# A change to a kernel

A Trainium2 kernel in raw Bass. Each change is traced through the code before it is run; then its result is given, and at the end why.

## The inputs

From the reference program:

~~~python
D_MODEL = 1024
BATCH = 1
SEQ = 512
DEPTH = 2
CHUNK = 64
HEAD_DIM = 64
A_HEADS = 8
A_KV_HEADS = 2
A_GROUP = A_HEADS // A_KV_HEADS
A_WINDOW = 128
A_WIN_CHUNKS = A_WINDOW // CHUNK
A_Q = A_HEADS * HEAD_DIM
A_KV = A_KV_HEADS * HEAD_DIM
B_HEADS = 8
B_HEAD_SIZE = 64
B_DIM = B_HEADS * B_HEAD_SIZE
R_DECAY = 64
R_ICLR = 64
R_VRES = 32
R_GATE = 128
B_GN_EPS = 64e-5
B_IN = 3 * B_DIM + R_DECAY + R_ICLR + R_GATE
EVEN_IN = A_Q + 2 * A_KV + B_IN
EVEN_OUT = A_Q + B_DIM
C_HEADS = 8
C_QK_DIM = 64
C_V_DIM = 2 * C_QK_DIM
C_DIM = C_HEADS * C_V_DIM
C_QK_COLS = C_HEADS * 2 * C_QK_DIM
ODD_IN = 2 * C_QK_COLS + C_DIM
SUBLN_EPS = 1e-5
Q_BLOCK = 128
D_FF = 2816
CONV_W = 3
LN_EPS = 1e-5
DEEPNORM_ALPHA = (2.0 * DEPTH) ** 0.25
DEEPNORM_BETA = (8.0 * DEPTH) ** -0.25
N_EVEN = (DEPTH + 1) // 2
N_ODD = DEPTH // 2
NEG_INF = -1e30
kernel_name = 'hybrid_swa_rwkv7_diffattn_encoder'
~~~

The reference program's inputs, by name, type and shape:

~~~text
x: float32 [1, 512, 1024]
ln_g: float32 [2, 2, 1024]
ln_b: float32 [2, 2, 1024]
ev_w_in: float32 [1, 1024, 2560]
ev_sinks: float32 [1, 8]
ev_mu: float32 [1, 1792]
ev_w0: float32 [1, 512]
ev_w2: float32 [1, 64, 512]
ev_a0: float32 [1, 512]
ev_a2: float32 [1, 64, 512]
ev_g2: float32 [1, 128, 512]
ev_k_k: float32 [1, 512]
ev_k_a: float32 [1, 512]
ev_r_k: float32 [1, 8, 64]
ev_gn_g: float32 [1, 512]
ev_gn_b: float32 [1, 512]
ev_v0: float32 [0, 512]
ev_v1: float32 [0, 512, 32]
ev_v2: float32 [0, 32, 512]
ev_w_out: float32 [1, 1024, 1024]
od_w_in: float32 [1, 1024, 3072]
od_lam: float32 [1, 4, 64]
od_subln_g: float32 [1, 128]
od_w_out: float32 [1, 1024, 1024]
ffn_w_up: float32 [2, 1024, 5632]
ffn_conv_w: float32 [2, 3, 5632]
ffn_conv_b: float32 [2, 5632]
ffn_w_down: float32 [2, 2816, 1024]
~~~

## The kernel

This version passes the check below. Parts that the changes do not touch are left out, as marked.

~~~python
import math
from contextlib import ExitStack
import concourse.bass as bass
from concourse import mybir
ALU = mybir.AluOpType
ACT = mybir.ActivationFunctionType
F32 = mybir.dt.float32
F32R = mybir.dt.float32r
I32 = mybir.dt.int32
U8 = mybir.dt.uint8
AX_X = mybir.AxisListType.X
P = 128
SEQ = 512
NT = SEQ // P
D = 1024
KT = D // P
DEPTH = 2
HD = 64
HEADS = 8
# ... lines 20 to 24 left out
EVEN_IN = B0 + 3 * B_DIM + 256
MU_TILES = (EVEN_IN - B0) // P
C_QK = 1024
F = 2816
FT = F // P
ALPHA = (2.0 * DEPTH) ** 0.25
LN_EPS = 1e-5
GN_EPS = 64e-5
SUBLN_EPS = 1e-5
LAM_INIT = 0.8 - 0.6 * math.exp(-0.3)
# ... lines 35 to 37 left out
SLAB = 2048
COLS = SLAB // KT
ROWS = SLAB // D
W_IN0 = 0
W_OUT0 = W_IN0 + EVEN_IN // COLS
W_UP0 = W_OUT0 + KT // ROWS
W_DN0 = W_UP0 + FT
W_IN1 = W_DN0 + FT // ROWS
W_OUT1 = W_IN1 + 3 * C_QK // COLS
W_UP1 = W_OUT1 + KT // ROWS
W_DN1 = W_UP1 + FT
W_END = W_DN1 + FT // ROWS
# ... lines 50 to 52 left out
N_CHAN = 30
N_CONV = 4 * 2 * FT
CONV_HALF = N_CONV // 2
# ... lines 56 to 70 left out
                now.append((kind, (t - lag) // 4))
        steps.append(now)
    return steps
# ... lines 74 to 79 stand in the diff
    with ExitStack() as ctx:
        def sb(name, shape, dt=F32, where=ctx):
            return where.enter_context(nc.sbuf_tensor(name, shape, dt))
        def sem(name):
            return ctx.enter_context(nc.semaphore(name))
        bank_pair = [ctx.enter_context(nc.psum_tensor(f"bank_pair{i}", [P, 2, 512], F32)) for i in range(4)]
        bank = [bank_pair[i // 2][:, i % 2, :] for i in range(8)]
        x_tok = sb("x_tok", [P, NT, D])
        w_raw = sb("w_raw", [P, 2, SLAB])
        w_hi = sb("w_hi", [P, 2, SLAB], F32R)
        w_lo = sb("w_lo", [P, 2, SLAB], F32R)
        ident = sb("ident", [P, P])
# ... lines 92 to 96 left out
        chan = sb("chan", [P, N_CHAN])
        one_minus = sb("one_minus", [P, N_CHAN])
        conv = sb("conv", [P, DEPTH, N_CONV])
# ... lines 100 to 104 left out
        sub_g = sb("sub_g", [P, 1])
        half_neg = sb("half_neg", [P, HEADS])
        w0_row = sb("w0_row", [1, B_DIM])
        ones_row = sb("ones_row", [1, P])
        small = sb("small", [P, 160])
        with ExitStack() as xs:
            xt_hi = sb("xt_hi", [P, KT, SEQ], F32R, xs)
            xt_lo = sb("xt_lo", [P, KT, SEQ], F32R, xs)
        tok = sb("tok", [P, 4, NT, B_DIM])
        A_TOK, B_TOK, K_TOK, V_TOK = range(4)
        with ExitStack() as m0:
# ... lines 116 to 127 left out
            with ExitStack() as u:
                prow = sb("prow", [P, 5, P], F32, u)
# ... lines 130 to 165 left out
        with ExitStack() as m2:
# ... lines 167 to 170 left out
            yt1 = sb("yt1", [P, KT, SEQ], F32, m2)
# ... lines 172 to 181 left out
        rs = y_tok[0:HEADS, :]
        neg_max = small[:, 0:4].rearrange("p (b m) -> p b m", b=2)
        den = small[:, 4:8].rearrange("p (b m) -> p b m", b=2)
# ... lines 185 to 191 stand in the diff
        gn_v = small[:, 76:84]
        cn = small[:, 84:100].rearrange("p (j n) -> p j n", j=4)
        zsc = small[:, 100:112].rearrange("p (j n) -> p j n", j=4)
# ... lines 195 to 201 stand in the diff
        w_landed = [sem(f"w_landed{i}") for i in range(2)]
        hi_done = sem("hi_done")
        lo_done = sem("lo_done")
        half_slab = sem("half_slab")
        consts_pool = sem("consts_pool")
        consts_dve = sem("consts_dve")
# ... lines 208 to 210 left out
        xt_l = sem("xt_l")
        mixed = sem("mixed")
        tile0_free = sem("tile0_free")
# ... lines 214 to 242 left out
        yt_done = sem("yt_done")
        act_split_h = sem("act_split_h")
# ... lines 245 to 251 stand in the diff
        conv_d = sem("conv_d")
        silu_a = sem("silu_a")
        tile1_a = sem("tile1_a"); tile1_d = sem("tile1_d")
        dve_at = sem("dve_at")
# ... lines 256 to 263 left out
        def w_cols(t, n):
            return t[:, slot(n), :].rearrange("p (k c) -> p k c", k=KT)
        def w_pair(t, n):
            return t[:, slot(n), :].rearrange("p (u k c) -> p u k c", u=2, k=KT)
        def w_rows(t, n):
            return t[:, slot(n), :].rearrange("p (r c) -> p r c", r=ROWS)
        block = ctx.enter_context(nc.Block())
        @block.sync
        def _(sp):
            def load(n, first, dst, src, at=0):
                sp.dma_start(dst, src).then_inc(w_landed[slot(first)], 16)
            def raw_free(n, late=True):
                if late:
                    sp.wait_ge(lo_done, n - 1)
# ... lines 278 to 283 left out
            def rows_slab(base, w, n0, i, s):
                n = base + n0 + s
                sp.wait_ge(lo_done, n - 1 + 2 * i)
# ... lines 287 to 292 left out
            def up(base, w):
                wv = w.rearrange("(k p) c -> p k c", p=P)
                with sp.Fori(0, FT // 2) as i:
                    for s in range(2):
                        sp.wait_ge(lo_done, base + s - 1 + 2 * i)
                        for u in range(2):
                            sp.dma_start(w_pair(w_raw, base + s)[:, u], wv[:, :, bass.ds(i * 2 * P + s * P + u * F, P)]) \
                                .then_inc(w_landed[slot(base + s)], 16)
# ... lines 301 to 309 left out
            with sp.Fori(0, (W_OUT1 - W_IN1) // 2) as i:
                for s in range(2):
                    sp.wait_ge(lo_done, W_IN1 + s - 1 + 2 * i)
                    for h in range(2):
                        sp.dma_start(w_cols(w_raw, W_IN1 + s)[:, 4 * h:4 * h + 4, :],
                                     in1[:, 4 * h:4 * h + 4, bass.ds(i * 2 * COLS + s * COLS, COLS)]) \
                            .then_inc(w_landed[slot(W_IN1 + s)], 16)
            out_rows(W_OUT1, od_w_out[0])
            up(W_UP1, ffn_w_up[1])
            down(W_DN1, ffn_w_down[1])
            for n in range(NT):
                sp.wait_ge(ln_x, 3 * NT + n + 1)
                sp.dma_start(out[0, n * P:(n + 1) * P, :], x_tok[:, n, :]).then_inc(stored, 16)
            sp.wait_ge(stored, 16 * NT)
        @block.gpsimd
        def _(pool):
            at = [0]
            def link(ins):
                at[0] += 1
                ins.then_inc(pool_at, 1)
                pool.wait_ge(pool_at, at[0])
            def split(n, i=0):
                pool.wait_ge(hi_done, n + 1 + 2 * i)
                pool.tensor_tensor(w_lo[:, slot(n), :], w_raw[:, slot(n), :], w_hi[:, slot(n), :].bitcast(F32),
# ... lines 334 to 346 stand in the diff
            pool.memset(pairsel[:], 0.0).then_inc(pool_at, 1)
            at[0] = 4
            pool.wait_ge(pool_at, 4)
            pool.affine_select(out=ident[:], in_=ident[:], compare_op=ALU.not_equal, fill=1.0, base=0,
                               pattern=[[-1, P]], channel_multiplier=1).then_inc(consts_pool, 1)
            pool.iota(iota_i[:, 0, :], [[-1, 4 * P]], base=3 * P, channel_multiplier=1).then_inc(consts_pool, 1)
            pool.iota(iota_i[:, 1, 0:P], [[1, P]], base=0, channel_multiplier=-1).then_inc(consts_pool, 1)
            pool.iota(iota_i[:, 2, 0:P], [[1, P]], base=0, channel_multiplier=0).then_inc(consts_pool, 1)
            pool.iota(iota_i[:, 3, 0:P], [[0, P]], base=0, channel_multiplier=1).then_inc(consts_pool, 1)
            link(pool.affine_select(out=headsel[:], in_=headsel[:], compare_op=ALU.is_ge, fill=0.0, base=0,
                                    pattern=[[P, B_TILES], [-HD, HEADS]], channel_multiplier=1))
            pool.affine_select(out=headsel[:], in_=headsel[:], compare_op=ALU.is_ge, fill=0.0, base=HD - 1,
                               pattern=[[-P, B_TILES], [HD, HEADS]], channel_multiplier=-1).then_inc(consts_pool, 1)
            link(pool.affine_select(out=headsel_t[:], in_=headsel_t[:], compare_op=ALU.is_ge, fill=0.0, base=0,
                                    pattern=[[P, B_TILES], [1, P]], channel_multiplier=-HD))
            pool.affine_select(out=headsel_t[:], in_=headsel_t[:], compare_op=ALU.is_ge, fill=0.0, base=HD - 1,
# ... lines 363 to 366 left out
            pool.memset(half_neg[:], -0.5).then_inc(consts_pool, 1)
# ... lines 368 to 370 left out
            for n in range(W_UP0):
                split(n)
                if n == W_OUT0 + 1:
# ... lines 374 to 377 left out
                    for c in range(NT):
# ... lines 379 to 381 left out
                        pool.tensor_tensor(gn_v, gn_v, half_neg[:], ALU.pow).then_inc(gn_pool, 1)
# ... lines 383 to 385 left out
                        link(pool.tensor_tensor(y_tok[:], y_tok[:], gn_gb[:, 0, :], ALU.mult))
                        link(pool.tensor_tensor(y_tok[:], y_tok[:], gn_gb[:, 1, :], ALU.add))
# ... lines 388 to 400 stand in the diff
            split(W_OUT1)
            split(W_OUT1 + 1)
# ... lines 403 to 411 stand in the diff
            split(W_END - 1)
            norm_round(3)
        @block.scalar
        def _(act):
            at = [0]
            def link(ins):
                at[0] += 1
                ins.then_inc(act_at, 1)
                act.wait_ge(act_at, at[0])
            def split(n, i=0, first=False):
                act.wait_ge(w_landed[slot(n)], 32 * (n // 2 + 1) + 32 * i)
# ... lines 423 to 434 stand in the diff
            def attention(items, banks, tiles, s_max, s_exp, s_t, s_tout, scores, probs, negs, dens, pt, sink, target, scale):
                for now in attention_steps(items):
                    for kind, i in now:
                        if kind == "S":
                            act.wait_ge(s_max, i + 1)
                            width = tiles(i)
                            for m in range(2):
                                ins = act.activation(probs(i, m, width), scores(i, m, width), ACT.Exp,
                                                     bias=negs(i)[:, m:m + 1], accum_out=dens(i)[:, m:m + 1])
# ... lines 444 to 447 left out
                        elif kind in "TY":
# ... lines 449 to 454 left out
                            else:
# ... lines 456 to 458 left out
                                else:
                                    act.activation(target(i), src, ACT.Copy, scale=scale).then_inc(s_tout, 1)
            act.nop().then_inc(tile1_a, 4)
            for n in range(NT):
                act.dma_start(x_tok[:, n, :], x[0, n * P:(n + 1) * P, :]).then_inc(x_in[n], 16)
            rows = [(0, R_MU, ev_mu[0].rearrange("(t p) -> t p", p=P)),
# ... lines 465 to 468 left out
                    (0, N_CHAN, od_subln_g)]
            for k, r0, src in rows:
                act.dma_start(prow[r0:r0 + src.shape[0], k, :], src).then_inc(par_rows, 16)
            n_rows = len(rows)
            for l in range(DEPTH):
                src = ffn_conv_w[l].rearrange("w (t p) -> (w t) p", p=P)
                act.dma_start(prow[0:CONV_HALF, 1 + 2 * l, :], src[0:CONV_HALF]).then_inc(par_rows, 16)
                act.dma_start(prow[0:3 * 2 * FT - CONV_HALF, 2 + 2 * l, :], src[CONV_HALF:3 * 2 * FT]).then_inc(par_rows, 16)
                act.dma_start(prow[3 * 2 * FT - CONV_HALF:CONV_HALF, 2 + 2 * l, :],
# ... lines 478 to 484 left out
            act.dma_start(lam_in[:], od_lam[0].partition_broadcast(P)).then_inc(par_rows, 16)
            n_rows += 6
# ... lines 487 to 494 stand in the diff
            def mix_target(t):
                if t == 0:
# ... lines 497 to 503 left out
            act.wait_ge(consts_dve, 3)
            for s in range(W_OUT0):
                for c in range(2):
                    t = 2 * s + c
                    if t < MIX_COUNT:
                        act.wait_ge(half_slab, t + 1)
                        r = mix_row(t)
                        act.activation(mix_target(t), bank[t % 4][:], ACT.Copy, scale=one_minus[:, r:r + 1]).then_inc(mixed, 1)
                split(s + 2)
                if s == 1:
                    act.wait_ge(tile0_free, 4 + 2)
# ... lines 515 to 529 left out
            for j in range(B_TILES):
                act.wait_ge(centred, 3 * j + 3)
                act.activation(eneg[:, j], epos[:, j, :, 1:P + 1], ACT.Exp, scale=-1.0).then_inc(act_at, 1)
                at[0] += 1
                act.wait_ge(act_at, at[0])
# ... lines 535 to 541 left out
            def rw_step(n, step, h):
# ... lines 543 to 547 left out
                elif step[0] == "P":
                    dst, src = pp[:, h], bank[4 * h + 1][:].rearrange("p (a c) -> p a c", a=4)
                elif step == "HG":
# ... lines 551 to 563 left out
                    if step == "P6" and n > 0:
                        gn_transposed(n - 1)
            gn_transposed(NT - 1)
# ... lines 567 to 575 stand in the diff
                with act.Fori(0, FT // 2) as i:
                    for s in range(2):
                        for u, buf in enumerate((cu, cg)):
                            act.wait_ge(half_slab, 2 * (base + s) + u + 1 + 4 * i)
                            act.wait_ge(conv_d, layer * 5 * FT + 5 * s + 5 + 10 * i)
                            act.activation(buf[:, s, :], bank[2 * s + u][:], ACT.Identity,
                                           bias=cw[:, 3, u, bass.ds(2 * i + s, 1)],
                                           scale=cw[:, 2, u, bass.ds(2 * i + s, 1)]).then_inc(conv_a, 1)
                        split(base + 2 + s, i)
                        act.wait_ge(conv_d, 10 + layer * 5 * FT + 5 * s + 4 + 10 * i)
                        act.activation(cg[:, s, :], cg[:, s, :], ACT.Silu).then_inc(silu_a, 1)
                n_down = FT // ROWS - (2 if last else 0)
# ... lines 588 to 597 stand in the diff
                    split(W_IN1 + 2 + s, i)
            with act.Fori(0, 2) as i:
                for s in range(2):
                    for c in range(2):
                        act.wait_ge(half_slab, 2 * W_IN1 + 8 + 2 * s + c + 1 + 4 * i)
                        act.activation(kc[:, bass.ds(4 * i + 2 * s + c, 1), :].rearrange("p o t -> p (o t)"),
                                       bank[2 * s + c][:], ACT.Copy).then_inc(tile1_a, 1)
                    split(W_IN1 + 6 + s, i)
            with act.Fori(0, 2) as i:
                for s in range(2):
                    split(W_IN1 + 10 + s, i)
            attention(C_ITEMS, C_BANKS, lambda i: P * (i // 8 + 1), c_max, c_exp, c_t, c_tout,
                      lambda i, m, w: bank[(i % 2) * 2 + m][:, 0:w], lambda i, m, w: sc[:, i % 2, m, 0:w],
                      lambda i: neg_max[:, i % 2, :],
# ... lines 612 to 620 stand in the diff
                pe.matmul(psum, hi, rhi, start=start, stop=False)
                pe.matmul(psum, hi, rlo, start=False, stop=False)
                return pe.matmul(psum, lo, rhi, start=False, stop=stop)
            def x_transposed(r):
                for n in range(NT):
                    if r == 0:
                        pe.wait_ge(x_in[n], 16)
                    else:
                        pe.wait_ge(ln_x, (r - 1) * NT + n + 1)
                    for h in range(2):
                        for k in range(4):
# ... lines 632 to 638 stand in the diff
                    ins = three(psum, hi[:, k, c * P:(c + 1) * P], lo[:, k, c * P:(c + 1) * P], xt_hi[:, k, :],
                                xt_lo[:, k, :], k == 0, k == KT - 1)
# ... lines 641 to 657 stand in the diff
            def attention(items, banks, tiles, s_s, s_read, per, bias, s_p, s_t, s_tout, s_v, s_yout, s_y, score, probs, value, y):
                for now in attention_steps(items):
                    for kind, i in now:
                        nb = tiles(i) if kind in "STV" else 4
                        if kind == "S":
                            if i >= 2:
                                pe.wait_ge(s_read, per * (i - 1))
                            for m in range(2):
                                q, k = score(i, m)
                                ins = pe.matmul(bank[(i % 2) * 2 + m][:, 0:nb * P], q, k, start=True, stop=bias is None)
                            if bias is not None:
                                for m in range(2):
                                    ins = pe.matmul(bank[(i % 2) * 2 + m][:, 0:nb * P], *bias(i), start=False, stop=True)
                            ins.then_inc(s_s, 1)
                        elif kind in "TY":
# ... lines 673 to 677 left out
                            for b, blk in enumerate(blocks):
                                ins = pe.transpose(bank[4 + use % 2][:, b * P:(b + 1) * P], blk, ident[:])
                            ins.then_inc(s_t, 1)
                        elif kind == "V":
                            pe.wait_ge(s_tout, banks[("T", i)] + 1)
                            if i % 4 == 0 and i >= 8:
                                pe.wait_ge(s_yout, i // 4 - 1)
                            for dst, terms in value(i):
                                for b, (p, v) in enumerate(terms):
# ... lines 687 to 701 stand in the diff
                        t = 2 * s + c
                        pe.wait_ge(tile0_free, t + 1 + 4 * i)
                        column_tile(s, c, bank[t][:])
            pe.wait_ge(tile0_free, 24)
            for n in range(NT):
                ins = pe.transpose(bank[0][:, n * P:(n + 1) * P], va_ch[:, n * P:(n + 1) * P], ident[:])
            ins.then_inc(va_ps, 1)
            pe.wait_ge(va_out, 1)
            def a_score(i, m):
                n, j = i // 4, i % 4
                lo = max(n - 1, 0) * P
                return (qa[m * HD:(m + 1) * HD, j, n * P:(n + 1) * P],
                        kdup[m * HD:(m + 1) * HD, j // 2, lo:(n + 1) * P])
# ... lines 715 to 835 left out
            def gn_transposes(n):
                pe.wait_ge(gn_pool, 3 * (n + 1))
                for j in range(B_TILES):
                    ins = pe.transpose(bank[3][:, j * P:(j + 1) * P], y_tok[:, j * P:(j + 1) * P], ident[:])
# ... lines 840 to 848 left out
                pe.matmul(bank[4 + j][:], g2[:, j * P:(j + 1) * P], gate_in[:], start=True, stop=True).then_inc(gate_ps, 1)
            gn_transposes(NT - 1)
            pe.wait_ge(gated, B_TILES)
# ... lines 852 to 859 stand in the diff
                            pe.wait_ge(conv_d, layer * 5 * FT + 5 * s + 3 + u + 10 * i)
                            for k in range(KT):
# ... lines 862 to 867 stand in the diff
                with pe.Fori(0, (FT // ROWS - 3) // 2) as i:
                    for s in range(2):
                        row_tiles(dn + 1 + s, i, act_hi, act_lo, False, False, f0 + ROWS * (1 + s))
                for s in (FT // ROWS - 2, FT // ROWS - 1):
# ... lines 872 to 879 stand in the diff
                            t = 2 * s + c
                            if part == 0:
                                pe.wait_ge(tile1_d, t + 1 + 4 * i)
                            elif t == 0:
                                pe.wait_ge(tile1_d, 12)
# ... lines 885 to 887 left out
                            column_tile(W_IN1 + s, c, bank[t][:])
            with pe.Fori(0, 2) as i:
                for s in range(2):
                    n = W_IN1 + 8 + s
                    pe.wait_ge(lo_done, n + 1 + 2 * i)
                    pe.wait_ge(tile1_d, 10 + 2 * s + 4 * i)
                    hi, lo = w_cols(w_hi, n), w_cols(w_lo, n)
                    for t in range(NT):
                        dst = bank[4 + 2 * s + t // 2][:, (t % 2) * COLS:(t % 2 + 1) * COLS]
                        for k in range(KT):
                            th, tl = xt_hi[:, k, t * P:(t + 1) * P], xt_lo[:, k, t * P:(t + 1) * P]
# ... lines 899 to 901 left out
                        if t % 2:
                            ins.then_inc(half_slab, 1)
            pe.wait_ge(tile1_d, 20)
# ... lines 905 to 917 left out
            out_projection(W_OUT1, yt_hi1, yt_lo1, KT + FT)
            x_transposed(3)
            mlp(W_UP1, 1, 2 * KT + FT)
        @block.vector
        def _(dve):
            at = [0]
            def link(ins):
# ... lines 925 to 961 stand in the diff
                dve.tensor_copy(hi[:, s, :], src).then_inc(act_split_h, 1)
                dve.wait_ge(act_split_h, f + 1 + 2 * i)
                dve.tensor_tensor(lo[:, s, :], src, hi[:, s, :].bitcast(F32), ALU.subtract).then_inc(act_split, 1)
            def attention(items, scores, dist, s_s, s_bias, s_max, s_exp, prev, sink, slope, s_v, finish_item, finish_group):
                for now in attention_steps(items):
                    for kind, i in now:
                        if kind == "S":
                            dve.wait_ge(s_s, i + 1)
                            if sink:
                                if i >= 3:
                                    dve.wait_ge(prev, transposed_banks(items)[("T", i - 3)] + 1)
                                for m in range(2):
                                    o, d, b = scores(i, m)
                                    dve.scalar_tensor_tensor(out=o, in0=d, scalar=-SLOPES[slope(i, m)], in1=b,
                                                             op0=ALU.mult, op1=ALU.add).then_inc(s_bias, 1)
# ... lines 977 to 996 left out
            dve.nop().then_inc(tile0_free, 4)
            dve.nop().then_inc(conv_d, 10)
            dve.nop().then_inc(tile1_d, 4)
# ... lines 1000 to 1012 left out
            link(dve.tensor_tensor(mask_t[:, 0, :], iota_i[:, 2, 0:P], iota_i[:, 3, 0:P], ALU.bitwise_xor))
            for k in range(LEVELS + 1):
# ... lines 1015 to 1025 stand in the diff
            dve.wait_ge(squashed, 1)
# ... lines 1027 to 1033 stand in the diff
                if t == 1:
                    return gate_in[:]
                j, which = (t - 2) % 4, (t - 2) // 4
# ... lines 1037 to 1039 left out
            for t in range(MIX_COUNT):
                dve.wait_ge(mixed, t + 1)
                o, r = mix_target(t), mix_row(t)
                dve.scalar_tensor_tensor(out=o[:, 1:SEQ], in0=bank[t % 4][:, 0:SEQ - 1], scalar=chan[:, r:r + 1],
                                         in1=o[:, 1:SEQ], op0=ALU.mult, op1=ALU.add).then_inc(tile0_free, 1)
            for t in range(MIX_COUNT, MIX_COUNT + 4):
                dve.wait_ge(half_slab, t + 1)
                dve.tensor_scalar(qa[:, t - MIX_COUNT, :], bank[t % 4][:], HD ** -0.5, None, ALU.mult).then_inc(tile0_free, 1)
            dve.wait_ge(half_slab, 19)
# ... lines 1049 to 1051 left out
            ins.then_inc(tile0_free, 1)
            dve.wait_ge(half_slab, 20)
            dve.tensor_copy(va_ch[:], bank[3][:]).then_inc(tile0_free, 1)
# ... lines 1055 to 1078 left out
            for j in range(B_TILES):
# ... lines 1080 to 1084 left out
                dve.tensor_tensor(epos[:, j, :, 1:P + 1], ls, cn[:, j, :].unsqueeze(2).to_broadcast([P, NT, P]),
                                  ALU.subtract).then_inc(centred, 1)
            dve.tensor_tensor(zsc, cn[:, :, 0:NT - 1], cn[:, :, 1:NT], ALU.add).then_inc(centred, 1)
# ... lines 1088 to 1156 left out
            def group_norm(n, part):
# ... lines 1158 to 1166 left out
                elif part == 1:
                    dve.wait_ge(gn_pool, 3 * n + 1)
                    link(dve.tensor_reduce(gn_v, s8, AX_X, ALU.add))
                    dve.tensor_scalar(gn_v, gn_v, 1.0 / HD, GN_EPS, ALU.mult, ALU.add).then_inc(gn_dve, 1)
# ... lines 1171 to 1189 left out
            def out_projection(base, yt, hi, lo, f0):
                dve.wait_ge(gated, B_TILES) if f0 == 0 else None
                for f in range(KT):
                    row_tile(yt[:, f, :], hi, lo, f0 + f, 0, f % 2, 2 * base + f - 1 if f >= 2 else None)
            def mlp(base, layer, f0):
                cw = conv[:, layer, :].rearrange("p (w u f) -> p w u f", w=4, u=2)
                with dve.Fori(0, FT // 2) as i:
                    for s in range(2):
                        done = 10 + layer * 5 * FT + 5 * s
                        for w, back in ((1, 1), (0, 2)):
                            for u, buf in enumerate((cu, cg)):
                                if w == 1:
                                    dve.wait_ge(conv_a, layer * 2 * FT + 2 * s + u + 1 + 4 * i)
                                else:
                                    dve.wait_ge(conv_d, done + u + 1 + 10 * i)
                                dve.scalar_tensor_tensor(out=buf[:, s, back:SEQ], in0=bank[2 * s + u][:, 0:SEQ - back],
                                                         scalar=cw[:, w, u, bass.ds(2 * i + s, 1)], in1=buf[:, s, back:SEQ],
                                                         op0=ALU.mult, op1=ALU.add).then_inc(conv_d, 1)
                        dve.wait_ge(silu_a, layer * FT + s + 1 + 2 * i)
                        dve.tensor_tensor(act_t[:, bass.ds(2 * i + s, 1), :].rearrange("p o t -> p (o t)"), cu[:, s, :],
                                          cg[:, s, :], ALU.mult).then_inc(conv_d, 1)
                for f in range(2):
                    dve.wait_ge(conv_d, 10 + (layer + 1) * 5 * FT)
                    row_tile(act_t[:, f, :], act_hi, act_lo, f0 + f, 0, f, None)
                with dve.Fori(0, FT // 2 - 1) as i:
                    for s in range(2):
                        src = act_t[:, bass.ds(2 * i + 2 + s, 1), :].rearrange("p o t -> p (o t)")
# ... lines 1217 to 1226 stand in the diff
                    dve.tensor_scalar(qc[:, bass.ds(4 * i + t, 1), :].rearrange("p o t -> p (o t)"), bank[t][:],
                                      HD ** -0.5, None, ALU.mult).then_inc(tile1_d, 1)
            with dve.Fori(0, 2) as i:
                for s in range(2):
                    for u in range(2):
                        dve.wait_ge(half_slab, 2 * W_IN1 + 16 + 2 * s + u + 1 + 4 * i)
                        dve.tensor_copy(vc[:, 2 * u:2 * u + 2, bass.ds(2 * COLS * i + COLS * s, COLS)],
                                        bank[4 + 2 * s + u][:].rearrange("p (n c) -> p n c", n=2)).then_inc(tile1_d, 1)
            for h in range(HEADS):
                ins = dve.tensor_scalar(slope_id[:, h, :], ident[:], -SLOPES[h], None, ALU.mult)
# ... lines 1237 to 1239 left out
            def c_item(i):
# ... lines 1241 to 1246 left out
                dve.scalar_tensor_tensor(out=pc[:, i % 2, 0:w], in0=sc[:, i % 2, 0, 0:w], scalar=den[:, i % 2, 0:1],
                                         in1=sc[:, i % 2, 1, 0:w], op0=ALU.mult, op1=ALU.add).then_inc(c_p, 1)
            def c_group(g):
# ... lines 1250 to 1256 left out
                dve.tensor_reduce(rms, ysq[:].rearrange("p (h c) -> p h c", h=4), AX_X, ALU.add).then_inc(c_sq, 1)
                dve.wait_ge(c_sq, 3 * g + 2)
                dve.tensor_scalar(rms, rms, 1.0 / P, SUBLN_EPS, ALU.mult, ALU.add).then_inc(c_sq, 1)
                dve.wait_ge(c_rms, g + 1)
                dve.tensor_tensor(y4, y4, rms.unsqueeze(2).to_broadcast([P, 4, P]), ALU.mult).then_inc(c_y, 1)
            attention(C_ITEMS, c_scores, None, c_s, None, c_max, c_exp, None, False, None, c_v,
                      c_item, c_group)
# ... lines 1264 to 1270 stand in the diff
_INS = ['x', 'ln_g', 'ln_b', 'ev_w_in', 'ev_sinks', 'ev_mu', 'ev_w0', 'ev_w2', 'ev_a0', 'ev_a2', 'ev_g2', 'ev_k_k', 'ev_k_a',
        'ev_r_k', 'ev_gn_g', 'ev_gn_b', 'ev_w_out', 'od_w_in', 'od_lam', 'od_subln_g', 'od_w_out',
        'ffn_w_up', 'ffn_conv_w', 'ffn_conv_b', 'ffn_w_down']
_OUTS = [((1, SEQ, D), 'float32')]
def kernel(**inputs):
# ... lines 1276 to 1285 left out
    for i, (shape, dtype) in enumerate(_OUTS):
# ... lines 1287 to 1291 left out
~~~

## The check

Each version is built for the chip and then run in the instruction-level simulator with its race detector on. The run must end, and the outputs must be finite and agree with the reference within bounds. A version can fail by a data race, a semaphore race, a deadlock, NaN or inf, wrong values, a read of memory that it has not written, or a refusal by the build. The simulator fills memory that was never written with NaN and refuses most reads of bytes that still belong to an earlier tile.

## Change 1, to the kernel above

~~~diff
--- before.py
+++ after.py
@@ -74,6 +74,9 @@
 def transposed_banks(items):
     order = [s for now in attention_steps(items) for s in now if s[0] in "TY"]
     return {s: n for n, s in enumerate(order)}
+def staggered(stages):
+    return [(stage, t - k) for t in range(NT + len(stages) - 1) for k, stage in reversed(list(enumerate(stages)))
+            if 0 <= t - k < NT]
 def encoder(nc, x, ln_g, ln_b, ev_w_in, ev_sinks, ev_mu, ev_w0, ev_w2, ev_a0, ev_a2, ev_g2, ev_k_k, ev_k_a,
             ev_r_k, ev_gn_g, ev_gn_b, ev_w_out, od_w_in, od_lam, od_subln_g, od_w_out,
             ffn_w_up, ffn_conv_w, ffn_conv_b, ffn_w_down, out):
@@ -185,7 +188,8 @@
         sink_e = small[:, 8:12].rearrange("p (b m) -> p b m", b=2)
         rden = small[:, 12:28].rearrange("p (b h) -> p b h", b=2)
         rms = small[:, 28:32]
-        bn = small[:, 32:56].rearrange("p (b s) -> p b s", b=4)[:, 0:4, :]
+        neg_mean = small[:, 32:36]
+        shift = small[:, 36:40]
         mv = small[:, 56:64].rearrange("p (n s) -> p n s", n=4)
         rstd = small[:, 64:68]
         gn_m = small[:, 68:76]
@@ -195,7 +199,7 @@
         bonus = small[:, 112:144].rearrange("p (n h) -> p n h", n=4)
         lam_s = small[:, 144:148]
         maxes = small[:, 148:150]
-        bn2 = sb("bn2", [P, 2, 6])
+        bn2 = sb("bn2", [P, 2, 2, 6])
         par_rows = sem("par_rows")
         par_gn = sem("par_gn")
         x_in = [sem(f"x_in{n}") for n in range(NT)]
@@ -245,7 +249,9 @@
         act_split = sem("act_split")
         ln_sum = sem("ln_sum")
         ln_rstd = sem("ln_rstd")
+        ln_norm = sem("ln_norm")
         ln_mul = sem("ln_mul")
+        acc_tile = sem("acc_tile")
         ln_x = sem("ln_x")
         gb_in = [sem(f"gb_in{i}") for i in range(4)]
         conv_a = sem("conv_a")
@@ -334,13 +340,17 @@
                                    ALU.subtract).then_inc(lo_done, 1)
             def norm_round(l):
                 gb = (ln_gb0, ln_gbf, ln_gb1, ln_gbf)[l]
-                for n in range(NT):
-                    pool.wait_ge(ln_sum, 3 * (l * NT + n + 1))
-                    pool.tensor_tensor(rstd[:, n:n + 1], mv[:, n, 1:2], half_neg[:, 0:1], ALU.pow).then_inc(ln_rstd, 1)
-                pool.wait_ge(gb_in[l], 32)
-                for n in range(NT):
-                    pool.wait_ge(ln_mul, 2 * (l * NT + n + 1))
-                    pool.tensor_tensor(x_tok[:, n, :], x_tok[:, n, :], gb[:, 1, :], ALU.add).then_inc(ln_x, 1)
+                for stage, n in staggered(("scale", "add")):
+                    if stage == "scale":
+                        pool.wait_ge(ln_sum, 2 * (l * NT + n + 1))
+                        link(pool.tensor_tensor(rstd[:, n:n + 1], mv[:, n, 1:2], half_neg[:, 0:1], ALU.pow))
+                        pool.tensor_tensor(shift[:, n:n + 1], neg_mean[:, n:n + 1], rstd[:, n:n + 1], ALU.mult) \
+                            .then_inc(ln_rstd, 1)
+                    else:
+                        if n == 0:
+                            pool.wait_ge(gb_in[l], 32)
+                        pool.wait_ge(ln_mul, l * NT + n + 1)
+                        pool.tensor_tensor(x_tok[:, n, :], x_tok[:, n, :], gb[:, 1, :], ALU.add).then_inc(ln_x, 1)
             pool.memset(ident[:], 0.0).then_inc(pool_at, 1)
             pool.memset(headsel[:], 1.0).then_inc(pool_at, 1)
             pool.memset(headsel_t[:], 1.0).then_inc(pool_at, 1)
@@ -388,13 +398,13 @@
                         pool.wait_ge(gn_dve, 4 * c + 4)
                         pool.tensor_tensor(y_tok[:], y_tok[:], tok[:, V_TOK, c, :], ALU.add).then_inc(gn_pool, 1)
             split(W_UP0)
+            norm_round(0)
             split(W_UP0 + 1)
-            norm_round(0)
             with pool.Fori(0, (W_IN1 + 1 - W_UP0 - 2) // 2) as i:
                 split(W_UP0 + 2, i)
                 split(W_UP0 + 3, i)
+            norm_round(1)
             split(W_IN1 + 1)
-            norm_round(1)
             with pool.Fori(0, (W_OUT1 - W_IN1 - 2) // 2) as i:
                 split(W_IN1 + 2, i)
                 split(W_IN1 + 3, i)
@@ -403,9 +413,10 @@
             for g in range(C_ITEMS // 4):
                 pool.wait_ge(c_sq, 3 * g + 3)
                 pool.tensor_tensor(rms, rms, half_neg[:, 0:4], ALU.pow).then_inc(c_rms, 1)
-            for n in range(W_OUT1 + 2, W_UP1 + 2):
+            for n in range(W_OUT1 + 2, W_UP1 + 1):
                 split(n)
             norm_round(2)
+            split(W_UP1 + 1)
             with pool.Fori(0, (W_END - W_UP1 - 3) // 2) as i:
                 split(W_UP1 + 2, i)
                 split(W_UP1 + 3, i)
@@ -423,12 +434,20 @@
                 if not first:
                     act.wait_ge(half_slab, 2 * (n - 1) + 4 * i)
                 act.activation(w_hi[:, slot(n), :], w_raw[:, slot(n), :], ACT.Copy).then_inc(hi_done, 1)
-            def x_transposed(r):
-                for n in range(NT):
+            def x_high(r, n):
+                if True:
                     for h in range(2):
                         act.wait_ge(xt_ps, 8 * r + 2 * n + h + 1)
                         act.activation(xt_hi[:, 4 * h:4 * h + 4, n * P:(n + 1) * P],
                                        bank[2 * n + h].rearrange("p (k t) -> p k t", k=4), ACT.Copy).then_inc(xt_h, 1)
+            def norm(l):
+                for stage, n in staggered(("normalise", "transposed", "high")):
+                    if stage == "normalise":
+                        act.wait_ge(ln_rstd, l * NT + n + 1)
+                        act.activation(x_tok[:, n, :], x_tok[:, n, :], ACT.Identity, bias=shift[:, n:n + 1],
+                                       scale=rstd[:, n:n + 1]).then_inc(ln_norm, 1)
+                    elif stage == "high" and l < 3:
+                        x_high(l + 1, n)
             def load_gb(l, gb):
                 act.dma_start(gb[:, 0, :], ln_g[l // 2, l % 2, :].partition_broadcast(P)).then_inc(gb_in[l], 16)
                 act.dma_start(gb[:, 1, :], ln_b[l // 2, l % 2, :].partition_broadcast(P)).then_inc(gb_in[l], 16)
@@ -487,8 +506,10 @@
             assert n_rows == N_PARAM_DMAS
             act.dma_start(gn_gb[:, 0, :], ev_gn_g[0].partition_broadcast(P)).then_inc(par_gn, 16)
             act.dma_start(gn_gb[:, 1, :], ev_gn_b[0].partition_broadcast(P)).then_inc(par_gn, 16)
-            split(0, first=True)
-            x_transposed(0)
+            for n in range(NT):
+                x_high(0, n)
+                if n == 1:
+                    split(0, first=True)
             split(1, first=True)
             act.wait_ge(consts_dve, 2)
             act.activation(lam_s[:, 2:4], lam_s[:, 0:2], ACT.Exp).then_inc(squashed, 1)
@@ -567,9 +588,10 @@
             load_gb(0, ln_gb0)
             def out_projection(base):
                 for s in range(KT // ROWS):
-                    split(base + s + 2)
+                    split(base + s + 2) if s < KT // ROWS - 1 else None
             out_projection(W_OUT0)
-            x_transposed(1)
+            norm(0)
+            split(W_UP0 + 1)
             load_gb(1, ln_gbf)
             def mlp(base, layer, last):
                 cw = conv[:, layer, :].rearrange("p (w u f) -> p w u f", w=4, u=2)
@@ -588,10 +610,11 @@
                 with act.Fori(0, n_down // 2) as i:
                     split(base + FT + 2, i)
                     split(base + FT + 3, i)
-                if n_down % 2:
+                if n_down % 2 and last:
                     split(base + FT + 2 + n_down - 1)
             mlp(W_UP0, 0, False)
-            x_transposed(2)
+            norm(1)
+            split(W_IN1 + 1)
             load_gb(2, ln_gb1)
             with act.Fori(0, 2) as i:
                 for s in range(2):
@@ -612,9 +635,11 @@
                       lambda i: den[:, i % 2, :], ptc, False,
                       lambda g: yt1[:, 4 * (g % 2):4 * (g % 2) + 4, (g // 2) * P:(g // 2 + 1) * P], sub_g[:, 0:1])
             out_projection(W_OUT1)
-            x_transposed(3)
+            norm(2)
+            split(W_UP1 + 1)
             load_gb(3, ln_gbf)
             mlp(W_UP1, 1, True)
+            norm(3)
         @block.tensor
         def _(pe):
             def three(psum, hi, lo, rhi, rlo, start, stop):
@@ -632,7 +657,21 @@
                             c = 4 * h + k
                             ins = pe.transpose(bank[2 * n + h][:, k * P:(k + 1) * P], x_tok[:, n, c * P:(c + 1) * P], ident[:])
                         ins.then_inc(xt_ps, 1)
-                pe.wait_ge(xt_l, 8 * (r + 1))
+            def first_slab(n, r, width, columns):
+                hi, lo = columns(w_hi, n), columns(w_lo, n)
+                pe.wait_ge(lo_done, n + 1)
+                for t in range(NT):
+                    pe.wait_ge(xt_l, 8 * r + 2 * (t + 1))
+                    for c in range(2):
+                        if t == 0:
+                            width(c)
+                        for k in range(KT):
+                            cols = (hi[:, c, k, :], lo[:, c, k, :]) if columns is w_pair else \
+                                (hi[:, k, c * P:(c + 1) * P], lo[:, k, c * P:(c + 1) * P])
+                            ins = three(bank[c][:, t * P:(t + 1) * P], *cols, xt_hi[:, k, t * P:(t + 1) * P],
+                                        xt_lo[:, k, t * P:(t + 1) * P], k == 0, k == KT - 1)
+                        if t == NT - 1:
+                            ins.then_inc(half_slab, 1)
             def column_tile(n, c, psum):
                 hi, lo = w_cols(w_hi, n), w_cols(w_lo, n)
                 for k in range(KT):
@@ -641,17 +680,21 @@
                 ins.then_inc(half_slab, 1)
             def row_tiles(n, i, hi, lo, first, last, f0, used=True):
                 pe.wait_ge(lo_done, n + 1 + 2 * i)
-                for r in range(ROWS):
-                    pe.wait_ge(act_split, f0 + r + 1 + 2 * ROWS * i)
-                    s = r
+                order = [(r, t) for t in range(NT) for r in range(ROWS)] if last else \
+                    [(r, t) for r in range(ROWS) for t in range(NT)]
+                for r, t in order:
+                    if t == 0:
+                        pe.wait_ge(act_split, f0 + r + 1 + 2 * ROWS * i)
                     wh, wl = w_rows(w_hi, n)[:, r, :], w_rows(w_lo, n)[:, r, :]
-                    for t in range(NT):
-                        ah, al = hi[:, s, t * P:(t + 1) * P], lo[:, s, t * P:(t + 1) * P]
-                        for q, (a, w) in enumerate(((ah, wh), (ah, wl), (al, wh))):
-                            for h in range(2):
-                                ins = pe.matmul(bank[2 * t + h][:], a, w[:, h * 512:(h + 1) * 512],
-                                                start=first and r == 0 and q == 0, stop=last and r == ROWS - 1 and q == 2)
-                    ins.then_inc(half_slab, 1)
+                    ah, al = hi[:, r, t * P:(t + 1) * P], lo[:, r, t * P:(t + 1) * P]
+                    for q, (a, w) in enumerate(((ah, wh), (ah, wl), (al, wh))):
+                        for h in range(2):
+                            ins = pe.matmul(bank[2 * t + h][:], a, w[:, h * 512:(h + 1) * 512],
+                                            start=first and r == 0 and q == 0, stop=last and r == ROWS - 1 and q == 2)
+                    if t == NT - 1:
+                        ins.then_inc(half_slab, 1)
+                    elif last and r == ROWS - 1:
+                        ins.then_inc(acc_tile, 1)
             def out_projection(base, hi, lo, f0):
                 for s in range(KT // ROWS):
                     row_tiles(base + s, 0, hi, lo, s == 0, s == KT // ROWS - 1, f0 + ROWS * s)
@@ -687,15 +730,19 @@
                                     ins = pe.matmul(bank[6 + i // 4 % 2][:, dst], p, v, start=b == 0, stop=b == len(terms) - 1)
                             ins.then_inc(s_v, 1)
             pe.wait_ge(consts_pool, 1)
+            x_transposed(0)
+            first_slab(0, 0, lambda c: pe.wait_ge(tile0_free, c + 1), w_cols)
             pe.wait_ge(par_rows, 16 * N_PARAM_DMAS)
-            pe.transpose(bank[0][:, 0:N_CHAN + 1], prow[0:N_CHAN + 1, 0, :], ident[0:N_CHAN + 1, 0:N_CHAN + 1])
+            pe.transpose(bank[6][:, 0:N_CHAN + 1], prow[0:N_CHAN + 1, 0, :], ident[0:N_CHAN + 1, 0:N_CHAN + 1])
             for q in range(4):
-                ins = pe.transpose(bank[1][:, q * CONV_HALF:(q + 1) * CONV_HALF], prow[0:CONV_HALF, 1 + q, :],
+                ins = pe.transpose(bank[7][:, q * CONV_HALF:(q + 1) * CONV_HALF], prow[0:CONV_HALF, 1 + q, :],
                                    ident[0:CONV_HALF, 0:CONV_HALF])
             ins.then_inc(par_ps, 1)
-            pe.wait_ge(consts_dve, 1)
-            x_transposed(0)
-            with pe.Fori(0, W_OUT0 // 2) as i:
+            pe.wait_ge(lo_done, 2)
+            for c in range(2):
+                pe.wait_ge(tile0_free, 3 + c)
+                column_tile(1, c, bank[2 + c])
+            with pe.Fori(1, W_OUT0 // 2) as i:
                 for s in range(2):
                     pe.wait_ge(lo_done, s + 1 + 2 * i)
                     for c in range(2):
@@ -852,8 +899,9 @@
             out_projection(W_OUT0, yt_hi0, yt_lo0, 0)
             x_transposed(1)
             def mlp(base, layer, f0):
-                with pe.Fori(0, FT // 2) as i:
-                    for s in range(2):
+                first_slab(base, 2 * layer + 1, lambda u: pe.wait_ge(conv_d, layer * 5 * FT + 3 + u), w_pair)
+                def up_tiles(s, i):
+                    if True:
                         pe.wait_ge(lo_done, base + s + 1 + 2 * i)
                         hi, lo = w_pair(w_hi, base + s), w_pair(w_lo, base + s)
                         for u in range(2):
@@ -862,6 +910,10 @@
                                 ins = three(bank[2 * s + u][:], hi[:, u, k, :], lo[:, u, k, :], xt_hi[:, k, :],
                                             xt_lo[:, k, :], k == 0, k == KT - 1)
                             ins.then_inc(half_slab, 1)
+                up_tiles(1, 0)
+                with pe.Fori(1, FT // 2) as i:
+                    for s in range(2):
+                        up_tiles(s, i)
                 dn = base + FT
                 pe.wait_ge(conv_d, 10 + (layer + 1) * 5 * FT)
                 row_tiles(dn, 0, act_hi, act_lo, True, False, f0)
@@ -872,8 +924,13 @@
                     row_tiles(dn + s, 0, act_hi, act_lo, False, s == FT // ROWS - 1, f0 + ROWS * s)
             mlp(W_UP0, 0, KT)
             x_transposed(2)
+            first_slab(W_IN1, 2, lambda c: pe.wait_ge(tile1_d, c + 1), w_cols)
+            pe.wait_ge(lo_done, W_IN1 + 2)
+            for c in range(2):
+                pe.wait_ge(tile1_d, 3 + c)
+                column_tile(W_IN1 + 1, c, bank[2 + c])
             for part in range(2):
-                with pe.Fori(0, 2) as i:
+                with pe.Fori(1 - part, 2) as i:
                     for s in range(2):
                         pe.wait_ge(lo_done, W_IN1 + 4 * part + s + 1 + 2 * i)
                         for c in range(2):
@@ -925,37 +982,41 @@
                 at[0] += 1
                 ins.then_inc(dve_at, 1)
                 dve.wait_ge(dve_at, at[0])
-            def x_transposed(r):
-                for n in range(NT):
+            def x_low(r, n):
+                if True:
                     for h in range(2):
                         dve.wait_ge(xt_h, 8 * r + 2 * n + h + 1)
                         view = (slice(None), slice(4 * h, 4 * h + 4), slice(n * P, (n + 1) * P))
                         dve.tensor_tensor(xt_lo[view], bank[2 * n + h].rearrange("p (k t) -> p k t", k=4),
                                           xt_hi[view].bitcast(F32), ALU.subtract).then_inc(xt_l, 1)
             def norm(l):
-                dve.wait_ge(half_slab, 2 * (W_UP0, W_IN1, W_UP1, W_END)[l])
                 gb = (ln_gb0, ln_gbf, ln_gb1, ln_gbf)[l]
-                for n in range(NT):
-                    for h in range(2):
-                        xs = x_tok[:, n, h * 512:(h + 1) * 512]
-                        link(dve.scalar_tensor_tensor(out=xs, in0=xs, scalar=ALPHA, in1=bank[2 * n + h][:],
-                                                      op0=ALU.mult, op1=ALU.add))
-                        ins = dve.bn_stats(bn2[:, h, :], xs)
-                        if h == 0:
-                            ins.then_inc(dve_at, 1)
-                            at[0] += 1
+                for stage, n in staggered(("statistics", "gain", "low")):
+                    if stage == "statistics":
+                        if n < NT - 1:
+                            dve.wait_ge(acc_tile, (NT - 1) * l + n + 1)
                         else:
-                            link(ins)
-                    dve.bn_aggr(mv[:, n, :], bn2[:]).then_inc(ln_sum, 1)
-                    dve.wait_ge(ln_sum, 3 * (l * NT + n) + 1)
-                    dve.tensor_scalar(mv[:, n, 1:2], mv[:, n, 1:2], LN_EPS, None, ALU.add).then_inc(ln_sum, 2)
-                dve.wait_ge(gb_in[l], 32)
-                for n in range(NT):
-                    dve.wait_ge(ln_rstd, l * NT + n + 1)
-                    dve.tensor_scalar(x_tok[:, n, :], x_tok[:, n, :], mv[:, n, 0:1], rstd[:, n:n + 1],
-                                      ALU.subtract, ALU.mult).then_inc(ln_mul, 1)
-                    dve.wait_ge(ln_mul, 2 * (l * NT + n) + 1)
-                    dve.tensor_tensor(x_tok[:, n, :], x_tok[:, n, :], gb[:, 0, :], ALU.mult).then_inc(ln_mul, 1)
+                            dve.wait_ge(half_slab, 2 * (W_UP0, W_IN1, W_UP1, W_END)[l])
+                        for h in range(2):
+                            xs = x_tok[:, n, h * 512:(h + 1) * 512]
+                            link(dve.scalar_tensor_tensor(out=xs, in0=xs, scalar=ALPHA, in1=bank[2 * n + h][:],
+                                                          op0=ALU.mult, op1=ALU.add))
+                            ins = dve.bn_stats(bn2[:, n % 2, h, :], xs)
+                            if h == 0:
+                                ins.then_inc(dve_at, 1)
+                                at[0] += 1
+                            else:
+                                link(ins)
+                        link(dve.bn_aggr(mv[:, n, :], bn2[:, n % 2]))
+                        dve.tensor_scalar(neg_mean[:, n:n + 1], mv[:, n, 0:1], -1.0, None, ALU.mult).then_inc(ln_sum, 1)
+                        dve.tensor_scalar(mv[:, n, 1:2], mv[:, n, 1:2], LN_EPS, None, ALU.add).then_inc(ln_sum, 1)
+                    elif stage == "gain":
+                        if n == 0:
+                            dve.wait_ge(gb_in[l], 32)
+                        dve.wait_ge(ln_norm, l * NT + n + 1)
+                        dve.tensor_tensor(x_tok[:, n, :], x_tok[:, n, :], gb[:, 0, :], ALU.mult).then_inc(ln_mul, 1)
+                    elif l < 3:
+                        x_low(l + 1, n)
             def row_tile(src, hi, lo, f, i, s, used):
                 if used is not None:
                     dve.wait_ge(half_slab, used)
@@ -1015,11 +1076,13 @@
                 link(dve.tensor_scalar(mask_t[:, 1, :], mask_t[:, 0, :], k, None, ALU.logical_shift_right))
                 link(dve.scalar_tensor_tensor(out=merge[:, k, :], in0=mask_t[:, 1, :], scalar=1.0, in1=tri4[:, 0, :],
                                               op0=ALU.is_equal, op1=ALU.mult))
+            for n in range(NT):
+                x_low(0, n)
             dve.wait_ge(par_ps, 1)
-            link(dve.tensor_copy(chan[:], bank[0][:, 0:N_CHAN]))
+            link(dve.tensor_copy(chan[:], bank[6][:, 0:N_CHAN]))
             link(dve.tensor_scalar(one_minus[:], chan[:], -1.0, 1.0, ALU.mult, ALU.add))
-            link(dve.tensor_scalar(sub_g[:], bank[0][:, N_CHAN:N_CHAN + 1], 1.0 - LAM_INIT, None, ALU.mult))
-            dve.tensor_copy(conv[:].rearrange("p l c -> p (l c)"), bank[1][:, 0:DEPTH * N_CONV]).then_inc(consts_dve, 1)
+            link(dve.tensor_scalar(sub_g[:], bank[6][:, N_CHAN:N_CHAN + 1], 1.0 - LAM_INIT, None, ALU.mult))
+            dve.tensor_copy(conv[:].rearrange("p l c -> p (l c)"), bank[7][:, 0:DEPTH * N_CONV]).then_inc(consts_dve, 1)
             lam = lam_in[:].rearrange("p (a b) d -> p a b d", b=2)
             link(dve.tensor_tensor(lam_in[:, 0:4:2, :], lam[:, :, 0, :], lam[:, :, 1, :], ALU.mult))
             dve.tensor_reduce(lam_s[:, 0:2], lam_in[:, 0:4:2, :], AX_X, ALU.add).then_inc(consts_dve, 1)
@@ -1027,7 +1090,6 @@
             link(dve.memset(lam_c[:, 0:1], 1.0))
             dve.scalar_tensor_tensor(out=lam_c[:, 1:2], in0=lam_s[:, 3:4], scalar=-LAM_INIT, in1=lam_s[:, 2:3],
                                      op0=ALU.add, op1=ALU.subtract).then_inc(consts_dve, 1)
-            x_transposed(0)
             def mix_target(t):
                 if t == 0:
                     return wa[:]
@@ -1217,10 +1279,8 @@
                         row_tile(src, act_hi, act_lo, f0 + 2 + s, i, s, 2 * (base + FT) + s + 1 + 2 * i)
             out_projection(W_OUT0, yt0, yt_hi0, yt_lo0, 0)
             norm(0)
-            x_transposed(1)
             mlp(W_UP0, 0, KT)
             norm(1)
-            x_transposed(2)
             with dve.Fori(0, 2) as i:
                 for t in range(4):
                     dve.wait_ge(half_slab, 2 * W_IN1 + t + 1 + 4 * i)
@@ -1264,7 +1324,6 @@
             dve.wait_ge(c_tout, len(C_BANKS))
             out_projection(W_OUT1, yt1, yt_hi1, yt_lo1, KT + FT)
             norm(2)
-            x_transposed(3)
             mlp(W_UP1, 1, 2 * KT + FT)
             norm(3)
 N_PARAM_DMAS = 18
~~~

### Trace

1. Hunks in order.
- `staggered(stages)`: a Python schedule of (stage, tile), later stages first.
- `bn` goes. `neg_mean` = small[32:36] and `shift` = small[36:40]. `bn2` becomes [P,2,2,6].
- New semaphores `ln_norm` and `acc_tile`.
- Pool `norm_round`: two stages, linked pow, new `shift` product, `ln_sum` counted 2 per tile, `ln_mul` 1 per tile.
- Pool `split(W_UP0+1)`, `split(W_IN1+1)` and `split(W_UP1+1)` move behind the norm rounds.
- ACT: `x_high`, `norm(l)` (in-place normalise of `x_tok`), start order, moved splits.
- PE: `x_transposed` loses its `xt_l` wait. `first_slab` is new (banks 0, 1). `row_tiles` is token-major when last. Parameter transposes go to banks 6, 7. Loops start at 1.
- DVE: `x_low`, staggered `norm`, constants read from banks 6, 7.

2. Small space. Columns 32:40 lie inside the old `bn` range 32:56, between `rms` (28:32) and `mv` (56:64). `bn2` grows from 48 to 96 bytes per partition, which is small.

3. Start on PE. `x_transposed(0)` fills banks 0..7, two per tile. `first_slab(0, 0, ...)` waits `lo_done` 1, then for t=0 `xt_l` 2. Each `xt_l` increment follows the DVE subtraction, which waited `xt_h`, so both readers have left banks 0 and 1. For t=3 `xt_l` 8 is met, so banks 6 and 7 are free before `bank[6]` and `bank[7]` take the parameters. Columns used in bank 7: 4*88 = 352, below 512.

4. Can the start deadlock? ACT runs `x_high(0,0)`, `x_high(0,1)`, `split(0)`, `x_high(0,2)`, `x_high(0,3)`, `split(1)`; none of these needs `par_ps`. Both splits use `first=True`, without a `half_slab` wait. DVE does all `x_low(0, n)` before `dve.wait_ge(par_ps, 1)`. Pool's `split(0)` needs `hi_done` 1. PE then gives `par_ps`, DVE gives `consts_dve` 2, ACT gives `squashed`. No cycle in the printed lines; lines 363 to 366 and 368 to 370 of Pool are left out.

5. The removed `pe.wait_ge(consts_dve, 1)` guarded banks 0 and 1. What protects banks 6 and 7 from later PE writes? PE next writes banks 2, 3 and then 0..3. The later banks come after `pe.wait_ge(tile0_free, 24)`, whose non-initial increments are DVE instructions after the constant copies, themselves behind `link` waits or earlier in strict FIFO order. Guarded.

6. Is `prow` overwritten before its now later transposes? `xt_hi` and `xt_lo` take 16 KiB each. `tok`, which is allocated after they close, takes 4*4*512*4 = 32 KiB, the same extent. `prow` comes after `tok`, so the early `x_high` and `x_low` writes miss it. ACT mix writes wait `consts_dve` 3, which follows `par_ps`.

7. `first_slab` accumulation. Four column slices share one bank. For each (t, c) all 24 matmuls finish before another group opens in that bank. The Trainium skill's PSUM page says a first matmul clears written bits of the bank, not data. Finished slice t=0 keeps its data when t=1 starts, and nothing adds to it again. The first product of each group starts and the others add to bits it set. Sound. `half_slab` rises once per c at t=3, two per slab as before.

8. PE counts. Start: slab 1 waits `lo_done` 2 and `tile0_free` 3, 4, met by the nop of 4; the loop from i=1 waits `lo_done` 3 and `tile0_free` 5 for t=0. MLP: `first_slab` waits `conv_d` layer*110+3+u, the old formula at s=0, i=0; `up_tiles(1, 0)` uses banks 2 and 3; the loop covers i=1..10. W_IN1: `tile1_d` 1, 2, 3, 4, then `Fori(1, 2)` in part 0 and `Fori(0, 2)` in part 1. All eight slabs are covered once.

9. `row_tiles` with last true: order (0,t0),(1,t0),(0,t1).... At t=0 both `act_split` waits are made. `acc_tile` rises after r=1 for t=0,1,2; `half_slab` rises twice at t=3. DVE waits `acc_tile` 3l+n+1, then `half_slab` for n=3. First values are 1, 2, 3; for l=3 they are 10, 11, 12. DVE reads banks 2n, 2n+1 while PE writes later pairs. No shared bank.

10. DVE `norm` order: stat0; gain0, stat1; low0, gain1, stat2; low1, gain2, stat3; low2, gain3; low3. Pool: scale0; add0, scale1; add1, scale2; .... ACT: norm0; norm1; high0, norm2; high1, norm3; high2; high3. Does low0 stall the chain? It needs high0, which follows normalise1, which needs scale1 and stat1, issued before low0. It also needs PE transpose 0, which needs `ln_x` of tile 0 (add0, after gain0). Met. PE's wait for tile 1 does not hold back transpose 0. Middle trip low1 needs high1, behind normalise2, behind stat2, which precedes low1. The last, low3, needs gain3, already issued. No cycle.

11. Are the Pool operands of `shift` complete? `pool.wait_ge(ln_sum, 2 * (l * NT + n + 1))` needs both DVE increments of tile n: `neg_mean`, then the epsilon add. The pow is linked before the product. `bn_aggr` is linked before both. `bn2[:, n % 2]` is reused only after a linked aggregate. Reuse of `mv`, `rstd`, `neg_mean` and `shift` in the next round follows `ln_norm` and `ln_mul` of this one. Value: x*rstd + (-mean)*rstd, the same normalisation; the ScalarE page allows per-partition scale and bias operands.

12. `x_tok` handover: DVE stat, `ln_sum`, Pool, `ln_rstd`, ACT, `ln_norm`, DVE gain, `ln_mul`, Pool add, `ln_x`, PE or SP. Every pair has a wait. `x_high(l+1, n)` writes `xt_hi` only after a PE transpose that follows the whole projection, so aliased data PE read is finished. PE transposes enter banks 2n, 2n+1 after stat n read them, by `ln_x`.

13. Slab sequence. ACT `out_projection` gives base+2, +3, +4 = next stage's first slab, then norm, then slab +1. Pool matches: W_UP0, norm, W_UP0+1; its loop of 16 reaches W_UP0+33 = W_IN1, norm, W_IN1+1. ACT layer 0: n_down 11, loop of 5 ends at base+FT+11 = W_IN1; the odd one is skipped and issued after `norm(1)`. Layer 1: n_down 9, four trips, then base+FT+10 = W_END-1. Pool's round 2 ends its range at W_UP1, then W_UP1+1, then 15 trips to +31, then W_END-1. `first_slab` needs only the first slab, so moving the second behind the norm cannot block it.

14. Gains: `load_gb(3, ln_gbf)` is issued after `norm(2)`, which depends on all round-1 reads through `ln_x`. DVE and Pool each wait `gb_in[l]` 32 before first use, and each load is issued before its norm.

15. Weighing. No fault found. The riskiest new access is the write of banks 0 and 1 by `first_slab` while later tiles are still being converted; `pe.wait_ge(xt_l, 8 * r + 2 * (t + 1))` closes it. Remaining doubt lies in left-out Pool lines and hidden aliases. The forecast is a pass.

Verdict before the run: it passes the check (chance of passing: 86 in 100).

### Result

The version passed the check.

## Why change 1 passed

A near version deadlocked:

~~~text
DeadlockException: Deadlock detected!
simulate(): machine quiescent with 67 timeline(s) still parked — deadlock:
  core 0 I-1150: parked on SemWait { wait: SyncWait { sync_type: semaphore, id: 174, ant_name: Some("ln_rstd"), wait_mode: sem_ge_imm, wait_value: Some(1), wait_reg: None }, receive_overhead_ns: 8 }
  core 0 I-3961: parked on SemWait { wait: SyncWait { sync_type: semaphore, id: 178, ant_name: Some("ln_x"), wait_mode: sem_ge_imm, wait_value: Some(1), wait_reg: None }, receive_overhead_ns: 29 }
[cut]
~~~

From that version to this one:

~~~diff
--- before.py
+++ after.py
@@ -399,11 +399,11 @@
                         pool.tensor_tensor(y_tok[:], y_tok[:], tok[:, V_TOK, c, :], ALU.add).then_inc(gn_pool, 1)
             split(W_UP0)
+            norm_round(0)
             split(W_UP0 + 1)
-            norm_round(0)
             with pool.Fori(0, (W_IN1 + 1 - W_UP0 - 2) // 2) as i:
                 split(W_UP0 + 2, i)
                 split(W_UP0 + 3, i)
+            norm_round(1)
             split(W_IN1 + 1)
-            norm_round(1)
             with pool.Fori(0, (W_OUT1 - W_IN1 - 2) // 2) as i:
                 split(W_IN1 + 2, i)
@@ -414,7 +414,8 @@
                 pool.wait_ge(c_sq, 3 * g + 3)
                 pool.tensor_tensor(rms, rms, half_neg[:, 0:4], ALU.pow).then_inc(c_rms, 1)
-            for n in range(W_OUT1 + 2, W_UP1 + 2):
+            for n in range(W_OUT1 + 2, W_UP1 + 1):
                 split(n)
             norm_round(2)
+            split(W_UP1 + 1)
             with pool.Fori(0, (W_END - W_UP1 - 3) // 2) as i:
                 split(W_UP1 + 2, i)
~~~

The pass depends on ACT and Pool both splitting the second slab of the next stage (`W_UP0 + 1`, `W_IN1 + 1`, `W_UP1 + 1`) behind the norm. ACT runs `norm(0)` and then `split(W_UP0 + 1)`. Its first normalise does `act.wait_ge(ln_rstd, l * NT + n + 1)`, value 1, which only Pool's `norm_round(0)` raises. Pool's split starts with `pool.wait_ge(hi_done, n + 1 + 2 * i)`, raised by ACT's split of the same slab. Pool therefore has to run `norm_round(0)` before `split(W_UP0 + 1)`, as this version does.

The near version has the two Pool lines the other way round. Pool waits for `hi_done` behind ACT's norm, and ACT waits for `ln_rstd` behind Pool's split. The message shows `ln_rstd` parked at 1, likely ACT's first normalise, and `ln_x` parked at 1, likely PE's `x_transposed(1)` at tile 0. Pool's own wait is in the cut part. Rounds 1 and 2 have the same inversion, but the run stopped before them.

In the kernel before the change, Pool also split first. That was safe because ACT's `out_projection` included the split of `W_UP0 + 1`, and ACT's queue had no wait on `ln_rstd`.

The rule comes from the code: each queue is in order, so a wait must not stand ahead of the work that its producer needs. The message confirms that the near order locks.

On a chip. No chip run of this version is shown, and a pass in the simulator leaves that open.

The trace in hindsight. The forecast was right. Step 13 decided it: it put Pool's order "W_UP0, norm, W_UP0+1" beside ACT's, and recounted the 16, 5, 4 and 15 loop trips correctly. It did not write out the `hi_done` and `ln_rstd` cycle that the order avoids; its stated reason for no block was what `first_slab` needs. Step 15 named the bank 0 and 1 write as riskiest, while the near run points to the split order.



Step 4 left Pool lines open, and step 6 relied on stack-like reuse of closed allocations. The pass settles both doubts for the simulator only.

To carry over. When an engine's in-order queue gains a wait on another engine's result, compare the order of all shared work on both queues: a wait of the second engine for something that the first makes only behind its new wait must not stand ahead of that result. Here the three Pool splits whose ACT splits moved behind `norm` had to move behind `norm_round` too; `split(W_UP0)` could stay ahead, because ACT makes that slab before `norm(0)`.
